# A change to a kernel

A Trainium2 kernel in raw Bass. Each change is traced through the code before it is run; then its result is given, and at the end why.

## The inputs

From the reference program:

~~~python
D_MODEL = 1024
BATCH = 1
SEQ = 512
DEPTH = 1
GRID_W = 64
CTX_LEN = 256
EPS = 1e-6
NA_HEADS = 8
HEAD_DIM = 64
NA_WIDTH = NA_HEADS * HEAD_DIM
NA_ROWS = 8
NA_COLS = 16
ROPE_THETA = 10000.0
SSD_HEADS = 8
SSD_HEAD_DIM = 64
SSD_WIDTH = SSD_HEADS * SSD_HEAD_DIM
SSD_GROUPS = 2
SSD_STATE = 128
SSD_CONV = 3
SSD_CHUNK = 128
GN = SSD_GROUPS * SSD_STATE
XBC_WIDTH = SSD_WIDTH + 2 * GN
MIX_WIDTH = NA_WIDTH + SSD_WIDTH
IN_WIDTH = 3 * NA_WIDTH + SSD_WIDTH + XBC_WIDTH + 2 * SSD_HEADS
D_FF = 2816
FFN_CONV = 3
N_MIXERS = 2
ATT_Q_HEADS = 16
ATT_KV_HEADS = 4
ATT_GROUP = ATT_Q_HEADS // ATT_KV_HEADS
ATT_HEAD_DIM = 64
WINDOW = 128
ATT_BLOCK = 128
REL_BUCKETS = 32
REL_MAX_DIST = 128
RET_HEADS = 4
RET_QK_DIM = D_MODEL // RET_HEADS
RET_V_DIM = 2 * RET_QK_DIM
RET_CHUNK = 128
ROPE_BASE = 10000.0
FFN_HIDDEN = -(-8 * D_MODEL // (3 * 256)) * 256
_drawn_inputs = setup_inputs
def setup_inputs(seed=0):
    out = dict(first_inputs(seed))
    for name, value in second_inputs(seed + 1).items():
        if name != "x":
            out[name + "_2"] = value
    return out
def setup_inputs(seed=0):
    import zlib
    import numpy as np
    out = dict(_drawn_inputs(seed))
    spreads = {}
    factors = {'ctx': 17.372,
     'rpb': 7.085,
     'ssd_conv_b': 8.0,
     'ssd_d': 8.0,
     'ffn_conv_b': 8.0,
     'att_sink_2': 8.0,
     'mix_norm_pre_2': 4.493,
     'mix_norm_post_2': 3.291,
     'ffn_norm_pre_2': 3.019,
     'ffn_norm_post_2': 4.415,
     'c_ctx': 5.075}
    for name, (base, spread) in spreads.items():
        noise = np.random.default_rng([zlib.crc32(name.encode()), seed]).standard_normal(out[name].shape)
        drawn = base * np.exp(spread * noise) if base else spread * noise
        out[name] = __import__('jax').numpy.asarray(drawn.astype(out[name].dtype))
    for name, factor in factors.items():
        out[name] = (out[name] * factor).astype(out[name].dtype)
    return out
~~~

## The kernel

This version passes the check below. Parts that the changes do not touch are left out, as marked.

~~~python
from contextlib import ExitStack
import concourse.bass as bass
import numpy as np
from concourse import mybir
ALU = mybir.AluOpType
ACT = mybir.ActivationFunctionType
F32 = mybir.dt.float32
F32R = mybir.dt.float32r
AX_X = mybir.AxisListType.X
P = 128
D = 1024
DC = D // P
S = 512
CTX = 256
ROWS = 8
# ... lines 16 to 21 left out
QH = 16
BUCKETS, MAX_DIST, WINDOW = 32, 128, 128
NEG = -1e30
BLK = 2048
B_IN, B_OUT, B_UP, B_DOWN = 0, 12, 16, 38
B_QKV, B_O, B_UP2, B_DOWN2, B_END = 49, 55, 59, 81, 92
# ... lines 28 to 33 left out
VARIANT = [0, 1, 1, 2]
# ... lines 35 to 48 left out
ARENA = 25088
A_HCTX, A_ACC1, A_VT, A_VCT, A_XSCT, A_BCT = 0, 2048, 6144, 8192, 9216, 10240
A_KT, A_KCT, A_X, A_XST, A_BT, A_CT, A_COS, A_SIN, A_TMP = 10752, 12800, 13824, 17920, 19968, 20992, 22016, 22528, 23040
A_QT, A_ZT = 13824, 15872
A_VCTX, A_VKEY, A_DTROW, A_XTOK, A_BTOK = 0, 2048, 22016, 6144, 22016
# ... lines 54 to 61 stand in the diff
    def __call__(self, ins):
        self.n += 1
        ins.then_inc(self.sem, 1)
        self.eng.wait_ge(self.sem, self.n + self.turn)
    def loop(self, i, per):
        self.turn, self.per, self.at = i * per, per, self.n
    def end(self, turns):
        assert self.n - self.at == self.per, (self.n - self.at, self.per)
        self.n, self.turn = self.at + self.per * turns, 0
def build(nc, T):
    es = ExitStack()
    with es:
        def sb(name, shape, dt=F32):
            return es.enter_context(nc.sbuf_tensor(name, shape, dt))
        def sem(name):
            return es.enter_context(nc.semaphore(name))
        ps = [es.enter_context(nc.psum_tensor(f"bank{i}", [P, 512], F32)) for i in range(8)]
# ... lines 79 to 81 left out
        h_hi = sb("h_hi", [P, DC, S], F32R)
        h_lo = sb("h_lo", [P, DC, S], F32R)
        ada = sb("ada_ring", [P, 2 * BLK])
        arena = sb("arena", [P, ARENA])
# ... lines 86 to 88 left out
        small = sb("small", [P, 1024])
        cdec = sb("chunk_decay", [P, 96])
        ysq_buf = sb("y_squares", [P, S])
        def view(tensor, at, *dims):
            v = tensor[:, at:at + int(np.prod(dims))]
            if len(dims) == 2:
                return v.rearrange("p (a b) -> p a b", b=dims[1])
# ... lines 96 to 101 stand in the diff
            return par[0:rows, PCOL[name][0]:PCOL[name][0] + PCOL[name][1]]
        def con_(name):
            return con[:, CCOL[name][0]:CCOL[name][0] + CCOL[name][1]]
        ident, trif, trib, ones = con_("ident"), con_("trif"), con_("trib"), con_("ones")
        conv = par_("conv").rearrange("p (t n) -> p t n", t=4)
        fconv = par_("fconv").rearrange("p (t n) -> p t n", t=4)
        silu_c, mod1, gain1 = view(small, 0, DC, 2), view(small, 16, 16, 2), view(small, 48, DC, 2)
        modb = view(small, 64, 32)
        gain2 = view(small, 96, DC)
        mod2 = view(small, 104, 48)
        silu_c2, gain3, gain4 = view(small, 152, DC), view(small, 160, DC), view(small, 168, DC)
        post1, post2 = view(small, 176, DC), view(small, 184, DC)
# ... lines 114 to 120 stand in the diff
        wend = view(small, 904, 2, 48)
        par_in, con_in, x_in, ctx_in, wdt_in, x_again, cs_in, con2_in = map(sem, (
            "par_in", "con_in", "x_in", "ctx_in", "wdt_in", "x_again", "cs_in", "con2_in"))
        raw_in = [sem(f"raw_in{s}") for s in range(2)]
        ada_in = [sem(f"ada_in{s}") for s in range(2)]
        row_in = [sem(f"row_in{s}") for s in range(4)]
        hi_done, lo_done = sem("hi_done"), sem("lo_done")
        half_used = sem("half_used")
        tile_free = sem("tile_free")
        z_done = sem("z_done")
        ctx_done, ctx_free = sem("ctx_done"), sem("ctx_free")
        silu_done, ada_used = sem("silu_done"), sem("ada_used")
        row_done, row_out, modt_done, mod_ready = sem("row_done"), sem("row_out"), sem("modt_done"), sem("mod_ready")
        dve_ch = sem("dve_chain")
        sq_done, sq_used, mean_done = sem("sq_done"), sem("sq_used"), sem("mean_done")
        xn_done, aff_done, h_low, hctx_ready = sem("xn_done"), sem("aff_done"), sem("h_low"), sem("hctx_ready")
        tap_done, tap_silu = sem("tap_done"), sem("tap_silu")
        dt_done, dt_act, dt_dve = sem("dt_done"), sem("dt_act"), sem("dt_dve")
        tr_done, tr_even, tr_odd = sem("tr_done"), sem("tr_even"), sem("tr_odd")
        col_done, modb_ready = sem("col_done"), sem("modb_ready")
        brow_done, brow_sb, brow_out = sem("brow_done"), sem("brow_sb"), sem("brow_out")
        bias_in, bias2_in = sem("bias_in"), sem("bias2_in")
        down_done, down_free = sem("down_done"), sem("down_free")
        g_hi, g_split = sem("g_hi"), sem("g_split")
        out_ready, out_done = sem("out_ready"), sem("out_done")
# ... lines 146 to 152 stand in the diff
        block = es.enter_context(nc.Block())
        row_slot = [ada[:, 0:BLK], ada[:, BLK:], A(A_ACC1, BLK), A(A_ACC1 + BLK, BLK)]
        X, XR, HC = A(A_X, DC, S), A(A_XR, DC, S), A(A_HCTX, DC, CTX)
        acc1, acc2 = A(A_ACC1, 4096), A(A_ACC2, 6144)
        HID, YN = A(A_HID, FC, S), A(A2_Y, DC, S)
        qT, kT, kcT, vT, vcT = A(A_QT, 4, S), A(A_KT, 4, S), A(A_KCT, 4, CTX), A(A_VT, 4, S), A(A_VCT, 4, CTX)
        xsT, xscT, bT, bcT, cT, zT = (A(A_XST, 4, S), A(A_XSCT, 4, CTX), A(A_BT, 2, S), A(A_BCT, 2, CTX),
# ... lines 160 to 162 left out
        mask = ada[:, 3072:3840].rearrange("p (v r c) -> p v r c", v=3, r=8)
# ... lines 164 to 167 left out
        def load_ada(eng, src, c, off=0):
            eng.wait_ge(ada_used, c - 1 + off)
            s = c % 2
            eng.dma_start(ada[:, s * BLK:(s + 1) * BLK], src).then_inc(ada_in[s], 16)
        def load_block(sp, b, off=0, wait_pe=False):
            if b >= 2 or not isinstance(off, int):
                sp.wait_ge(lo_done, (b - 1) + off)
# ... lines 175 to 178 left out
        def high(act, b, off=0):
            act.wait_ge(raw_in[b % 2], 16 * (b // 2 + 1) + off * 8)
# ... lines 181 to 183 left out
        def low(pool, b, off=0):
            pool.wait_ge(hi_done, b + 1 + off)
            if b >= 2:
                pool.wait_ge(half_used, 2 * (b - 1) + 2 * off)
            for q in range(4):
                part = slice(q * 512, q * 512 + 512)
                last = nc.gpsimd.tensor_tensor(w_lo[b % 2][:, part], w_raw[b % 2][:, part], w_hi[b % 2][:, part], ALU.subtract)
            last.then_inc(lo_done, 1)
        def chunk_products(b, ft, bank, k):
            hi, lo = (w[b % 2][:, :].rearrange("p (f k n) -> p f k n", f=2, k=DC) for w in (w_hi, w_lo))
# ... lines 194 to 196 left out
        def products(pe, b, ft, bank, off=0):
# ... lines 198 to 220 left out
        def down_products(pe, b, off, gslot, first, last_block):
            pe.wait_ge(lo_done, b + 1 + off)
            hi, lo = (w[b % 2][:, :].rearrange("p (k f n) -> p k f n", k=2, f=DC) for w in (w_hi, w_lo))
# ... lines 224 to 241 left out
        root_done, sink_ready, scale_done, scale_out, sqf_done, sqf_used, fold = map(sem, (
# ... lines 243 to 245 left out
        def squares(act, r, c, src, buf, n=S):
# ... lines 247 to 250 left out
        def add_squares(dve, r, c, buf, n=S):
# ... lines 252 to 262 left out
        def mean(pe, r, buf, bank, n=S):
# ... lines 264 to 268 left out
        def root(act, r, bank, n=S):
# ... lines 270 to 274 left out
        def spread(pe, r, bank, n=S, of=None):
# ... lines 276 to 280 left out
        def affine(act, m, gain, shift, xn, hb):
            for c in range(DC):
# ... lines 283 to 288 left out
                nc.scalar.activation(hb[:, c % 2, :], src, ACT.Identity, bias=shift(c),
                                     scale=gain(c)).then_inc(aff_done, 1)
        def normalise(dve, m, src, xn, hb, bank):
            for c in range(DC + 1):
# ... lines 293 to 297 left out
                if c >= 1:
                    dve.wait_ge(aff_done, 8 * m + c)
                    nc.vector.tensor_tensor(h_lo[:, c - 1, :], hb[:, (c - 1) % 2, :], h_hi[:, c - 1, :],
                                            ALU.subtract).then_inc(h_low, 1)
# ... lines 302 to 305 left out
        wdt_ready, hctx_scaled, xr_done, v2_done, v2_free, mod2_ready, wdt_h, vwin_ready = map(sem, (
            "wdt_ready", "hctx_scaled", "xr_done", "v2_done", "v2_free", "mod2_ready", "wdt_h", "vwin_ready"))
        F_OUT, F_UP, F_QKV, F_O, F_UP2 = 20, 28, 72, 84, 92
# ... lines 309 to 320 left out
        for c in range(0, 6, 2):
            src = [(bT, k * 128) if k < 4 else (bcT, (k - 4) * 128) for k in (c, c + 1)]
            TR.append(([v[:, f, at:at + 128] for v, at in src for f in range(2)],
                       btok[:, c:c + 2, :].rearrange("p a b -> p (a b)")))
        N_TR, TR_DT = len(TR), 11
        def unit1(u):
            hh, t = u // 4, u % 4
            pp = slice(64 * hh, 64 * hh + 64)
# ... lines 329 to 363 stand in the diff
            with pe.Fori(0, LOOPS) as i:
                def scores(u):
                    if u == 0:
                        pe.wait_ge(s["staged"], (i + 1) * a["staged"])
                    if u >= 3:
                        pe.wait_ge(s["probs"], i * U + u - 2)
                    for m, ((c0, c1), q, k) in enumerate(a["unit"](u)["prods"]):
                        if m == 0:
                            nc.tensor.matmul(ps[u % 3][:, c0:c1], a["unit"](u)["flip"], a["bias"](u, i), start=True, stop=False)
                        last = nc.tensor.matmul(ps[u % 3][:, c0:c1], q, k, start=m > 0, stop=True)
                    last.then_inc(s["scores"], 1)
                def turn(u):
                    pe.wait_ge(s["probs"], i * U + u + 1)
                    if u >= 2:
                        pe.wait_ge(s["ptout"], i * U + u - 1)
                    for kb in range(a["unit"](u)["n"]):
                        part = slice(kb * 128, (kb + 1) * 128)
                        last = nc.tensor.transpose(ps[3 + u % 2][:, part], a["prob"][:, u % 3, part], ident)
                    last.then_inc(s["ptr"], 1)
                def weigh(u):
                    n = a["unit"](u)["n"]
                    pe.wait_ge(s["ptout"], i * U + u + 1)
                    if u % 4 == 0 and u >= 8:
                        pe.wait_ge(s["ofree"], i * (U // 4) + u // 4 - 1)
                    for kb in range(n):
                        last = nc.tensor.matmul(ps[5 + u // 4 % 2][:, 64 * (u % 4):64 * (u % 4) + 64],
                                                a["pt"][:, u % 2, kb * 128:(kb + 1) * 128],
                                                a["v"](u, kb, i), start=kb == 0, stop=kb == n - 1)
                    last.then_inc(s["outs"], 1)
                def back(pair):
                    pe.wait_ge(s["ofree"], i * (U // 4) + 2 * pair + 2)
                    for t in range(4):
                        last = nc.tensor.transpose(ps[7][:, t * 128:(t + 1) * 128], a["otok"][:, t, :], ident)
                    last.then_inc(s["otr"], 1)
                for u in range(U + 4):
# ... lines 399 to 406 left out
                    if u == U + 3:
                        back(U // 8 - 1)
        def attention_act(act, a):
            s, U, NP = a["s"], a["U"], a["U"] // 8
            with act.Fori(0, LOOPS) as i:
                def probs(u):
                    w = a["unit"](u)["width"]
# ... lines 414 to 422 stand in the diff
                    w = a["unit"](u)["width"]
                    act.wait_ge(s["ptr"], i * U + u + 1)
                    if u >= 2:
                        act.wait_ge(s["outs"], i * U + u - 1)
                    nc.scalar.activation(a["pt"][:, u % 2, 0:w], ps[3 + u % 2][:, 0:w], ACT.Copy).then_inc(s["ptout"], 1)
                for u in range(U + 4):
                    if 2 <= u < U + 2:
                        out(u - 2)
                    if u < U:
                        probs(u)
                    if u >= 4 and (u - 4) % 8 == 7:
                        pair = (u - 4) // 8
                        act.wait_ge(s["otr"], i * NP + pair + 1)
                        dst, src = a["place"](h_hi, i, pair)
                        nc.scalar.activation(dst, src, ACT.Copy).then_inc(s["ohi"], 1)
# ... lines 438 to 471 stand in the diff
                    if u >= 4 and u % 4 == 3:
                        free((u - 4) // 4)
                        if (u - 4) % 8 == 7:
                            pair = (u - 4) // 8
                            dve.wait_ge(s["ohi"], i * NP + pair + 1)
                            dst, src = a["place"](h_lo, i, pair)
# ... lines 478 to 483 stand in the diff
        x_dt = [A(A_XDT + 512 * u, 512) for u in range(4)]
        c_exp = [A(A_CS + 1024 * u, 8, 128) for u in range(4)]
        cbm = [A(A_CB + 512 * u, 4, 128) for u in range(2)]
        ex = [A(A_E + 1024 * u, 8, 128) for u in range(2)]
        y_root = small[:, 1004:1008]
# ... lines 489 to 498 left out
        def ssd_pool():
            pool = nc.gpsimd
            pool.wait_ge(at1["outs"], 32)
# ... lines 502 to 523 left out
        def ssd_pe(pe):
# ... lines 525 to 550 left out
            def outputs(c):
# ... lines 552 to 555 left out
                for h in range(HEADS):
                    hp, hh = h // 2, h % 2
# ... lines 558 to 684 left out
        def _(sp):
# ... lines 686 to 722 left out
            def stage_pair(i):
                for dst, src in ((A(A_QST, 512), qT), (A(A_KST, 512), kT), (kcst, kcT)):
                    sp.dma_start(dst, src[:, bass.ds(i, 1), :].rearrange("p a n -> p (a n)")).then_inc(at1["staged"], 16)
            stage_pair(0)
            with sp.Fori(0, LOOPS - 1) as i:
                sp.wait_ge(at1["scores"], (i + 1) * 8)
# ... lines 729 to 743 left out
            src = bass.AP(tensor=brow_dram.tensor, offset=0, ap=[[1, P], [512, QH], [1, 384]])
            sp.wait_ge(brow_out, 16)
            sp.dma_start(A(A2_BIAS, QH, 384), src).then_inc(bias2_in, 16)
            with sp.Fori(0, 3) as i:
# ... lines 748 to 763 stand in the diff
            load_block(sp, 91)
            for c in range(DC):
                sp.wait_ge(out_odd if c % 2 else out_ready, c // 2 + 1)
# ... lines 767 to 769 left out
        def _(pool):
            def lows(b0, blocks):
                with pool.Fori(0, blocks // 2) as i:
                    low(pool, b0, 2 * i)
                    low(pool, b0 + 1, 2 * i)
# ... lines 775 to 778 left out
            lows(B_OUT + 2, 36)
            for f in range(DC):
                pool.wait_ge(sqf_done, f + 1)
                if f == 0:
                    nc.gpsimd.tensor_copy(SQF[:, 2, :], SQF[:, 0, :]).then_inc(sqf_used, 1)
# ... lines 784 to 791 stand in the diff
                    nc.gpsimd.tensor_tensor(XR[:, f, :], XR[:, f, :], YN[:, f, :], ALU.add).then_inc(done, 1)
            odd_sums(0, xr_odd)
            low(pool, 61)
            lows(62, 30)
            odd_sums(8, out_odd)
        @block.tensor
        def _(pe):
# ... lines 799 to 857 left out
            pe.wait_ge(tile_free, 20)
            pe.wait_ge(tap_silu, 14)
            for k, (srcs, _) in enumerate(TR):
# ... lines 861 to 875 left out
                for m, src in enumerate(srcs):
                    last = nc.tensor.transpose(ps[k % 4][:, m * 128:(m + 1) * 128], src, ident)
                last.then_inc(tr_done, 1)
            pe.wait_ge(tr_even, (N_TR + 1) // 2)
            pe.wait_ge(tr_odd, N_TR // 2)
# ... lines 881 to 887 stand in the diff
                    for n in range(4):
                        pe.wait_ge(tile_free, f0 + n - 3 + 4 * i)
                        products(pe, b0 + n // 2, n % 2, ps[n], 2 * i)
# ... lines 891 to 908 left out
            for k in range(4, DC):
                pe.wait_ge(sd["lo"], k - 3)
# ... lines 911 to 921 left out
            pe.wait_ge(tile_free, F_UP)
            lead(pe, B_UP, 8)
            rest(B_UP, F_UP, 11)
            pe.wait_ge(tile_free, F_QKV)
# ... lines 926 to 937 left out
            spread(pe, 3, 5, of=both_scale).then_inc(scale_out, 1)
            spread(pe, 3, 6).then_inc(scale_out, 1)
            pe.wait_ge(mod2_ready, 1)
            lead(pe, B_QKV, 16)
            rest(B_QKV, F_QKV, 3)
            pe.wait_ge(tile_free, F_QKV + 4)
# ... lines 944 to 956 stand in the diff
            for f in range(DC):
                pe.wait_ge(sq_done, 40 + f + 1)
                for t in range(4):
                    last = nc.tensor.matmul(ps[5][:, t:t + 1], SQ2[:, f % 2, t * P:(t + 1) * P], con_("mean")[:, 0:1],
# ... lines 961 to 965 left out
            pe.wait_ge(tile_free, F_UP2)
            lead(pe, B_UP2, 24)
            rest(B_UP2, F_UP2, 11)
            pe.wait_ge(tile_free, F_UP2 + 44)
# ... lines 970 to 973 left out
        def _(act):
            act.wait_ge(par_in, 16)
            nc.scalar.activation(silu_c, par_("cvec").rearrange("p (a b) -> p a b", b=2), ACT.Silu).then_inc(silu_done, 1)
            nc.scalar.activation(silu_c2, par_("c2"), ACT.Silu).then_inc(silu_done, 1)
# ... lines 978 to 997 left out
            for c in range(DC):
                nc.scalar.activation(HC[:, c, :], HC[:, c, :], ACT.Identity, bias=mod1[:, c, 1:2],
                                     scale=gain1[:, c, 1:2]).then_inc(hctx_ready, 1)
            taps = 0
            for n, (kind, j) in enumerate(KINDS):
                if 5 <= n < 19:
                    load_ada(act, T["ada1"][n + 5], n + 5)
                if kind in ("xs", "b", "c"):
# ... lines 1006 to 1009 left out
                    for dst, src, buf, made, summed in todo:
# ... lines 1011 to 1014 left out
                        nc.scalar.activation(buf, src, ACT.Identity, bias=conv[:, 3, m:m + 1],
                                             scale=conv[:, 1, m:m + 1]).then_inc(tap_done, 1)
                        act.wait_ge(summed, n + 1)
                        nc.scalar.activation(dst[:, j, :], buf, ACT.Silu).then_inc(tap_silu, 1)
                if kind == "z" and j == 0:
                    act.wait_ge(dt_done, 1)
                    act.wait_ge(tile_free, 20)
                    nc.scalar.activation(dtrow[0][:, 0:S], ps[6][0:16, :], ACT.Identity, bias=par_("dtb", 16))
                    nc.scalar.activation(dtrow[0][:, S:], ps[7][0:16, 0:CTX], ACT.Identity, bias=par_("dtb", 16)).then_inc(dt_act, 1)
                    nc.scalar.activation(neg_a, par_("alog", 16), ACT.Exp).then_inc(dt_act, 1)
                    act.wait_ge(dt_dve, 1)
                    nc.scalar.activation(dtrow[1], dtrow[1], ACT.Exp).then_inc(dt_act, 1)
# ... lines 1027 to 1034 left out
                    high(act, n // 2 + 2)
            for k in range(0, N_TR, 2):
                act.wait_ge(tr_done, k + 1)
                nc.scalar.activation(TR[k][1], ps[k % 4][:, 0:512], ACT.Copy).then_inc(tr_even, 1)
# ... lines 1039 to 1045 stand in the diff
                    for u in range(2):
                        act.wait_ge(tile_free, f0 + 2 * u - 2 + 4 * i)
                        act.wait_ge(half_used, 2 * b0 + 2 * u + 1 + 4 * i)
                        if taps0 is not None:
                            j = 2 * i + u
                            nc.scalar.activation(HB2[:, u, :], ps[2 * u][:, :], ACT.Identity, bias=fconv[:, 3, bass.ds(j, 1)],
                                                 scale=fconv[:, 1, bass.ds(j, 1)]).then_inc(tap_done, 1)
                            act.wait_ge(tile_free, f0 + 2 * u + 1 + 4 * i)
# ... lines 1054 to 1057 left out
            def hidden_high(b0, t, off=0):
                act.wait_ge(half_used, 2 * b0 + (2 * (t - 1) if t >= 2 else 0) + 2 * off)
                src = HID[:, bass.ds(2 * t + 2 * off, 2), :]
                nc.scalar.activation(h_hi[:, 2 * (t % 2):2 * (t % 2) + 2, :], src, ACT.Copy).then_inc(g_hi, 1)
            def down_act(b0, f_end):
                hidden_high(b0, 0)
                hidden_high(b0, 1)
                act.wait_ge(tile_free, f_end)
# ... lines 1066 to 1071 left out
            for n in range(8):
                act.wait_ge(tile_free, F_OUT + n + 1)
# ... lines 1074 to 1082 left out
            for f in range(DC):
# ... lines 1084 to 1089 left out
                nc.scalar.activation(SQF[:, f % 2, :], XR[:, f, :], ACT.Square, scale=par_("final")[:, f:f + 1]).then_inc(sqf_done, 1)
            root(act, 3, 4)
            act.wait_ge(fold, 2)
            nc.scalar.activation(f_root, fcol, ACT.Sqrt, bias=con_("eps")).then_inc(fold, 1)
            act.wait_ge(mod2_ready, 1)
# ... lines 1095 to 1101 stand in the diff
                if n % 2:
                    high(act, B_O + n // 2 + 2)
            root(act, 4, 4)
# ... lines 1105 to 1119 left out
        def _(dve):
            link = Chain(dve, dve_ch)
# ... lines 1122 to 1175 left out
            def rope(src, dst, scale):
                nc.vector.scalar_tensor_tensor(out=tmp[:, 0, :], in0=src[:, :], scalar=scale, in1=cosT, op0=ALU.mult, op1=ALU.mult)
                for q in range(4):
                    to, of = slice(32 * q, 32 * q + 32), slice(32 * (q ^ 1), 32 * (q ^ 1) + 32)
# ... lines 1180 to 1188 left out
            for n, (kind, j) in enumerate(KINDS):
                if kind == "z":
                    break
                bank, cbank = ps[n % 4], ps[4 + n % 2][:, 0:CTX]
# ... lines 1193 to 1262 left out
            for d in range(2):
                w = wend[:, d, :].rearrange("p (c h) -> p c h", c=6)
                last = nc.vector.tensor_tensor(w, w, dtok[:, :, 8 * d:8 * d + 8], ALU.mult)
# ... lines 1266 to 1272 stand in the diff
                dve.wait_ge(half_used, 2 * B_OUT + n + 1)
                nc.vector.scalar_tensor_tensor(out=XR[:, n, :], in0=ps[n % 4][:, :], scalar=modb[:, n:n + 1], in1=XR[:, n, :],
                                               op0=ALU.mult, op1=ALU.add).then_inc(tile_free, 1)
# ... lines 1276 to 1279 left out
            with dve.Fori(0, 11) as i:
                link.loop(i, 2 * 8)
                for u in range(2):
# ... lines 1283 to 1288 left out
                    nc.vector.tensor_tensor(HID[:, bass.ds(j, 1), :].rearrange("p a n -> p (a n)"), HB2[:, u, :], ps[2 * u + 1][:, :],
                                            ALU.mult).then_inc(tile_free, 1)
                link.end(11)
            def hidden_low(g0, t, off=0):
                dve.wait_ge(g_hi, g0 + t + 1 + off)
                part = slice(2 * (t % 2), 2 * (t % 2) + 2)
                nc.vector.tensor_tensor(h_lo[:, part, :], HID[:, bass.ds(2 * t + 2 * off, 2), :], h_hi[:, part, :],
                                        ALU.subtract).then_inc(g_split, 1)
# ... lines 1297 to 1307 left out
            for f in range(DC):
                dve.wait_ge(*((down_done, f + 1) if f < DC - 1 else (half_used, 2 * B_QKV)))
                nc.vector.scalar_tensor_tensor(out=XR[:, f, :], in0=ps[f][:, :], scalar=modb[:, 24 + f:25 + f], in1=XR[:, f, :],
                                               op0=ALU.mult, op1=ALU.add).then_inc(down_free, 1)
# ... lines 1312 to 1320 left out
            nc.vector.tensor_tensor(post2, mod2[:, 40:48], par_("ffnpost"), ALU.mult).then_inc(mod2_ready, 1)
# ... lines 1322 to 1332 left out
            for f in range(DC):
                nc.vector.scalar_tensor_tensor(out=XR[:, f, :], in0=XR[:, f, :], scalar=par_("final")[:, f:f + 1], in1=ps[6][:, :],
                                               op0=ALU.mult, op1=ALU.mult).then_inc(xr_done, 1)
            for n in range(12):
# ... lines 1337 to 1355 stand in the diff
                add_squares(dve, 4, n, SQ2)
            def add_normed(r, bank, post, done):
                for f in range(DC):
                    nc.vector.scalar_tensor_tensor(out=YN[:, f, :], in0=YN[:, f, :], scalar=post[:, f:f + 1], in1=ps[bank][:, :],
                                                   op0=ALU.mult, op1=ALU.mult).then_inc(yn_done, 1)
                    if f % 2 == 0:
                        dve.wait_ge(yn_done, 8 * (r // 5) + f + 1)
                        nc.vector.tensor_tensor(XR[:, f, :], XR[:, f, :], YN[:, f, :], ALU.add).then_inc(done, 1)
# ... lines 1364 to 1369 left out
            with dve.Fori(0, 11) as i:
                for u in range(2):
                    dve.wait_ge(tap_silu, 36 + u + 1 + 2 * i)
                    dve.wait_ge(half_used, 2 * B_UP2 + 2 * u + 2 + 4 * i)
                    nc.vector.tensor_tensor(HID[:, bass.ds(2 * i + u, 1), :].rearrange("p a n -> p (a n)"), HB2[:, u, :],
                                            ps[2 * u + 1][:, :], ALU.mult).then_inc(tile_free, 2)
# ... lines 1376 to 1393 left out
def constants():
# ... lines 1395 to 1401 left out
    mask = np.zeros((P, 3, 8, 32), f32)
    for t in range(4):
# ... lines 1404 to 1407 left out
        mask[:, VARIANT[t]] = np.where(np.tile(inside, (8, 1)), 0.0, NEG).astype(f32)[:, None, :]
# ... lines 1409 to 1419 left out
def kernel(**inputs):
# ... lines 1421 to 1460 left out
    for name, v in p.items():
        at, n = PCOL[name]
# ... lines 1463 to 1465 left out
    con, mask, cs, con2 = constants()
# ... lines 1467 to 1479 left out
~~~

## The check

Each version is built for the chip and then run in the instruction-level simulator with its race detector on. The run must end, and the outputs must be finite and agree with the reference within bounds. A version can fail by a data race, a semaphore race, a deadlock, NaN or inf, wrong values, a read of memory that it has not written, or a refusal by the build. The simulator fills memory that was never written with NaN and refuses most reads of bytes that still belong to an earlier tile.

## Change 1, to the kernel above

~~~diff
--- before.py
+++ after.py
@@ -54,8 +54,7 @@
 A_QST, A_KST, A_PROB, A_PT, A_OTOK = 1024, 1536, 9216, 23552, 24576
 A_HIN, A_XW, A_STATE, A_XDT, A_CS, A_CB, A_E = 2048, 0, 1024, 0, 10240, 14336, 22016
 A_XR, A_HID, A_ACC2, A_T, A_SQ = 0, 4096, 15360, 21504, 23552
-A2_Q, A2_K, A2_VT, A2_VTOK, A2_BIAS, A2_QST, A2_KST = 4096, 8192, 10240, 11264, 12288, 18432, 19456
-A2_PROB, A2_PT, A2_OTOK, A2_Y = 19968, 21504, 22528, 4096
+A2_Q, A2_K, A2_BIAS, A2_PROB, A2_PT, A2_Y = 4096, 8192, 12288, 18432, 21504, 4096
 class Chain:
     def __init__(self, eng, sem):
         self.eng, self.sem, self.n, self.turn = eng, sem, 0, 0
@@ -96,6 +95,8 @@
             if len(dims) == 3:
                 return v.rearrange("p (a b c) -> p a b c", b=dims[1], c=dims[2])
             return v
+        def view4(tensor, at, a, b, c):
+            return tensor[:, at:at + a * b * c].rearrange("p (a b c) -> p a b c", b=b, c=c)
         def A(at, *dims):
             return view(arena, at, *dims)
         def par_(name, rows=P):
@@ -114,7 +115,7 @@
         neg_max, row_sum, row_inv, sink_e = (view(small, 192 + 16 * k, 16) for k in range(4))
         kcst = view(small, 256, CTX)
         neg_a = small[0:16, 512:513]
-        sink_now = small[:, 514:518]
+        neg_sink, sink_in = view(small, 192 + 64, 16), view(small, 192 + 80, 16)
         dtok = view(small, 520, 6, 32)
         cscol = view(small, 712, 2, 48)
         tmp48 = view(small, 808, 2, 48)
@@ -146,7 +147,8 @@
         yn_done, xr_odd, out_odd = sem("yn_done"), sem("xr_odd"), sem("out_odd")
         names = ("staged", "scores", "nmax", "probs", "ptr", "ptout", "outs", "ofree", "otr", "ohi", "olo")
         at1 = {n: sem(f"att1_{n}") for n in names}
-        at2 = {n: sem(f"att2_{n}") for n in names}
+        at2 = {n: sem(f"att2_{n}") for n in ("zero", "flip", "bias", "scores", "nmax", "probs", "sinkin", "sinke", "rinv", "norm",
+                                              "ptr", "pt_act", "pt_dve", "pv", "ohi", "olo")}
         sd = {n: sem(f"ssd_{n}") for n in ("tr", "tok", "cs", "col", "wend", "xw", "st", "stf", "cb", "cbf", "bc",
                                            "dmin", "dexp", "e", "bcf", "m", "y", "yf", "yz", "sq", "mean", "root", "yn", "hi", "lo")}
         brow_dram = nc.dram_tensor("bias_rows", (16, 512), F32, kind="Internal").ap()
@@ -329,35 +331,17 @@
             q = A(A_QST, 512)[pp, t * 128:(t + 1) * 128]
             prods = [((0, 256), q, tokens(A(A_KST, 512)[pp], KEY_COL[t], 32)), ((256, 512), q, kcst[pp])]
             return dict(hh=hh, t=t, prods=prods, n=4, width=512, flip=con_("flip16"))
-        def unit2(u):
-            hq, t = u // 4, u % 4
-            pp = slice(64 * (hq % 2), 64 * (hq % 2) + 64)
-            lo, hi = max(t - 1, 0), min(t + 1, 3) + 1
-            q = A(A2_QST, 2, 512)[pp, hq // 2, t * 128:(t + 1) * 128]
-            prods = [((0, 128 * (hi - lo)), q, A(A2_KST, 512)[pp, lo * 128:hi * 128])]
-            return dict(hh=hq % 2, t=t, prods=prods, n=hi - lo, width=128 * (hi - lo), lo=lo, hq=hq,
-                        flip=con_("flip"))
         def v1(u, kb, i):
             col = bass.ds(i * 128 + 64 * (u // 4), 64)
             return vkey[:, 2 * (u % 4) + kb, col] if kb < 2 else vctx[:, kb - 2, col]
-        def v2(u, kb, i):
-            return A(A2_VTOK, 4, 256)[:, unit2(u)["lo"] + kb, bass.ds(i * 64, 64)]
         def place1(buf, i, pair):
             dst = buf[:, bass.ds(i, 1), :].rearrange("p a (r t c) -> p (a t) r c", r=ROWS, t=4)
             return dst, ps[7][:, :].rearrange("p (t r c) -> p t r c", t=4, r=ROWS)
-        def place2(buf, i, pair):
-            return buf[:, bass.ds(i * 2 + pair, 1), :].rearrange("p a n -> p (a n)"), ps[7][:, :]
         def bias1(u, i):
             at = VAR_AT[VARIANT[u % 4]]
             return bias_w[:, :, bass.ds(i * 2 + u // 4, 1), at:at + 32].rearrange("p r a c -> p (r a) c")
-        def bias2(u, i):
-            d = unit2(u)
-            add = A(A2_BIAS, QH, 384)[:, bass.ds(i * 4 + d["hq"], 1), (1 - (d["t"] - d["lo"])) * 128:]
-            return add[:, :, 0:d["width"]].rearrange("p a n -> p (a n)")
-        ATT = {1: dict(s=at1, U=8, unit=unit1, v=v1, place=place1, bias=bias1, sink=None, staged=48,
-                       prob=A(A_PROB, 3, 512), pt=A(A_PT, 2, 512), otok=A(A_OTOK, 4, 128)),
-               2: dict(s=at2, U=16, unit=unit2, v=v2, place=place2, bias=bias2, sink=par_("sink"), staged=32,
-                       prob=A(A2_PROB, 3, 512), pt=A(A2_PT, 2, 512), otok=A(A2_OTOK, 4, 128))}
+        ATT1 = dict(s=at1, U=8, unit=unit1, v=v1, place=place1, bias=bias1, staged=48,
+                    prob=A(A_PROB, 3, 512), pt=A(A_PT, 2, 512), otok=A(A_OTOK, 4, 128))
         LOOPS = 4
         def attention_pe(pe, a):
             s, U = a["s"], a["U"]
@@ -414,9 +398,6 @@
                     act.wait_ge(s["nmax"], i * U + u + 1)
                     if u >= 3:
                         act.wait_ge(s["ptr"], i * U + u - 2)
-                    if a["sink"] is not None and u % 4 == 3:
-                        nc.scalar.activation(sink_e[:, u - 3:u + 1], neg_max[:, u - 3:u + 1], ACT.Exp,
-                                             bias=sink_now[:, u // 4:u // 4 + 1])
                     nc.scalar.activation(a["prob"][:, u % 3, 0:w], ps[u % 3][:, 0:w], ACT.Exp,
                                          bias=neg_max[:, u:u + 1], accum_out=row_sum[:, u:u + 1]).then_inc(s["probs"], 1)
                 def out(u):
@@ -438,34 +419,23 @@
         def attention_dve(dve, link, a):
             s, U, NP = a["s"], a["U"], a["U"] // 8
             with dve.Fori(0, LOOPS) as i:
-                link.loop(i, U + U // 2 if a["sink"] is not None else U + U // 4)
+                link.loop(i, U + U // 4)
                 def top(u):
                     w = a["unit"](u)["width"]
                     dve.wait_ge(s["scores"], i * U + u + 1)
-                    if a["sink"] is None:
-                        out = ps[u % 3][:, 0:256].rearrange("p (r c) -> p r c", r=ROWS)
-                        link(nc.vector.tensor_tensor(out, out, mask[:, VARIANT[u % 4]], ALU.add))
-                        nc.vector.tensor_reduce(neg_max[:, u:u + 1], ps[u % 3][:, 0:w], AX_X, ALU.max,
-                                                negate=True).then_inc(s["nmax"], 1)
-                    else:
-                        link(nc.vector.tensor_reduce(neg_max[:, u:u + 1], ps[u % 3][:, 0:w], AX_X, ALU.max))
-                        nc.vector.tensor_scalar(neg_max[:, u:u + 1], neg_max[:, u:u + 1],
-                                                sink_now[:, u // 4:u // 4 + 1], -1.0, ALU.max,
-                                                ALU.mult).then_inc(s["nmax"], 1)
+                    out = ps[u % 3][:, 0:256].rearrange("p (r c) -> p r c", r=ROWS)
+                    link(nc.vector.tensor_tensor(out, out, mask[:, VARIANT[u % 4]], ALU.add))
+                    nc.vector.tensor_reduce(neg_max[:, u:u + 1], ps[u % 3][:, 0:w], AX_X, ALU.max,
+                                            negate=True).then_inc(s["nmax"], 1)
                 def free(h):
                     four = slice(4 * h, 4 * h + 4)
                     dve.wait_ge(s["probs"], i * U + 4 * h + 4)
-                    if a["sink"] is not None:
-                        link(nc.vector.tensor_tensor(row_sum[:, four], row_sum[:, four], sink_e[:, four], ALU.add))
                     link(nc.vector.reciprocal(row_inv[:, four], row_sum[:, four]))
                     dve.wait_ge(s["outs"], i * U + 4 * h + 4)
                     nc.vector.tensor_tensor(a["otok"][:, :, 64 * (h % 2):64 * (h % 2) + 64],
                                             ps[5 + h % 2][:, 0:256].rearrange("p (t n) -> p t n", t=4),
                                             row_inv[:, four].unsqueeze(2).to_broadcast([P, 4, 64]), ALU.mult)\
                         .then_inc(s["ofree"], 1)
-                if a["sink"] is not None:
-                    nc.vector.tensor_copy(sink_now, a["sink"][:, bass.ds(i * 4, 4)]).then_inc(sink_ready, 1)
-                    dve.wait_ge(sink_ready, i + 1)
                 for u in range(U + 4):
                     if u < U:
                         top(u)
@@ -478,6 +448,157 @@
                             nc.vector.tensor_tensor(dst, src, a["place"](h_hi, i, pair)[0], ALU.subtract)\
                                 .then_inc(s["olo"], 1)
                 link.end(LOOPS)
+        NG = 16
+        q2, k2, b2 = A(A2_Q, 8, 512), view4(arena, A2_K, 4, 2, 512), A(A2_BIAS, QH, 384)
+        prob2, pt2 = A(A2_PROB, 8, 384), view4(arena, A2_PT, 2, 3, 512)
+        vt2, vtok2 = view(ada, 0, 2, 512), view4(ada, 1024, 4, 4, 128)
+        def span2(G):
+            g, t = G // 4, G % 4
+            lo, hi = max(t - 1, 0), min(t + 1, 3) + 1
+            return g, t, lo, hi
+        def heads2(bank, odd):
+            return bank[64 * odd:64 * odd + 64, :].rearrange("p (a b n) -> p a b n", a=2, b=2)[:, :, odd, :]
+        def attention2_pe(pe):
+            s = at2
+            for h in range(QH):
+                if h >= 2:
+                    pe.wait_ge(s["bias"], h - 1)
+                nc.tensor.matmul(ps[6 + h % 2][:, 0:384], con_("flip"), b2[:, h, :], start=True, stop=True).then_inc(s["flip"], 1)
+            def scores(G, hq):
+                g, t, lo, hi = span2(G)
+                u = 4 * G + hq
+                if u >= 3:
+                    pe.wait_ge(s["probs"], u - 2)
+                nc.tensor.matmul(ps[u % 3][:, 0:128 * (hi - lo)], q2[:, 2 * g + hq // 2, t * 128:(t + 1) * 128],
+                                 k2[:, g, hq % 2, lo * 128:hi * 128], start=True, stop=True).then_inc(s["scores"], 1)
+            def turn(G, hq):
+                g, t, lo, hi = span2(G)
+                u = 4 * G + hq
+                pe.wait_ge(s["norm"], u + 1)
+                if hq == 1 and G:
+                    pe.wait_ge(s["pt_dve"], G)
+                elif u >= 2:
+                    pe.wait_ge(s["pt_act"], 3 * ((u - 2) // 4) + (u - 2) % 4 + 1)
+                for kb in range(hi - lo):
+                    part = slice(kb * 128, (kb + 1) * 128)
+                    last = nc.tensor.transpose(ps[3 + u % 2][:, part], prob2[:, u % 8, part], ident)
+                last.then_inc(s["ptr"], 1)
+            def weigh(G):
+                g, t, lo, hi = span2(G)
+                pe.wait_ge(s["pt_act"], 3 * G + 3)
+                pe.wait_ge(s["pt_dve"], G + 1)
+                if G >= 2:
+                    pe.wait_ge(s["olo"], 2 * (G - 1))
+                for kb in range(hi - lo):
+                    last = nc.tensor.matmul(ps[5 + G % 2][:, :], vtok2[:, lo + kb, g, :], pt2[:, G % 2, kb, :],
+                                            start=kb == 0, stop=kb == hi - lo - 1)
+                last.then_inc(s["pv"], 1)
+            pe.wait_ge(s["bias"], QH)
+            for G in range(NG + 2):
+                if G < NG:
+                    scores(G, 0)
+                    scores(G, 1)
+                if G >= 2:
+                    weigh(G - 2)
+                if G < NG:
+                    scores(G, 2)
+                    scores(G, 3)
+                if 1 <= G <= NG:
+                    for hq in range(4):
+                        turn(G - 1, hq)
+        def attention2_act(act):
+            s = at2
+            for h in range(QH):
+                act.wait_ge(s["flip"], h + 1)
+                nc.scalar.activation(b2[:, h, :], ps[6 + h % 2][:, 0:384], ACT.Copy).then_inc(s["bias"], 1)
+            def exp(G, hq):
+                g, t, lo, hi = span2(G)
+                u = 4 * G + hq
+                act.wait_ge(s["nmax"], u + 1)
+                if u >= 8:
+                    act.wait_ge(s["ptr"], u - 7)
+                w = 128 * (hi - lo)
+                nc.scalar.activation(prob2[:, u % 8, 0:w], ps[u % 3][:, 0:w], ACT.Exp, scale=-1.0, bias=neg_max[:, u % 16:u % 16 + 1],
+                                     accum_out=row_sum[:, u % 16:u % 16 + 1]).then_inc(s["probs"], 1)
+            def copy(G, hq):
+                g, t, lo, hi = span2(G)
+                u = 4 * G + hq
+                act.wait_ge(s["ptr"], u + 1)
+                if G >= 2:
+                    act.wait_ge(s["pv"], G - 1)
+                n = hi - lo
+                nc.scalar.activation(pt2[:, G % 2, 0:n, hq * 128:(hq + 1) * 128],
+                                     ps[3 + u % 2][:, 0:128 * n].rearrange("p (k q) -> p k q", k=n), ACT.Copy).then_inc(s["pt_act"], 1)
+            def out_high(G):
+                g, t, lo, hi = span2(G)
+                act.wait_ge(s["pv"], G + 1)
+                for odd in range(2):
+                    nc.scalar.activation(h_hi[64 * odd:64 * odd + 64, 2 * g:2 * g + 2, t * 128:(t + 1) * 128],
+                                         heads2(ps[5 + G % 2], odd), ACT.Copy).then_inc(s["ohi"], 1)
+            for G in range(NG + 2):
+                four = slice(4 * (G % 4), 4 * (G % 4) + 4)
+                if G < NG:
+                    for hq in range(4):
+                        exp(G, hq)
+                    act.wait_ge(s["sinkin"], G + 1)
+                    nc.scalar.activation(sink_e[:, four], sink_in[:, four], ACT.Exp).then_inc(s["sinke"], 1)
+                if G >= 2:
+                    out_high(G - 2)
+                if 1 <= G <= NG:
+                    for hq in range(3):
+                        copy(G - 1, hq)
+        def attention2_dve(dve, link):
+            s = at2
+            link(nc.vector.tensor_scalar(neg_sink, par_("sink"), -1.0, None, ALU.mult))
+            dve.wait_ge(s["bias"], QH)
+            def top(G, hq):
+                g, t, lo, hi = span2(G)
+                u, w, off = 4 * G + hq, 128 * (hi - lo), (1 - (t - lo)) * 128
+                dve.wait_ge(s["scores"], u + 1)
+                h = 4 * g + hq
+                nc.vector.tensor_tensor_reduce(out=ps[u % 3][:, 0:w], in0=ps[u % 3][:, 0:w], in1=b2[:, h, off:off + w], scale=-1.0,
+                                               scalar=neg_sink[:, h:h + 1], op0=ALU.add, op1=ALU.min,
+                                               accum_out=neg_max[:, u % 16:u % 16 + 1]).then_inc(s["nmax"], 1)
+            def out_low(G):
+                g, t, lo, hi = span2(G)
+                for odd in range(2):
+                    dve.wait_ge(s["ohi"], 2 * G + odd + 1)
+                    to = (slice(64 * odd, 64 * odd + 64), slice(2 * g, 2 * g + 2), slice(t * 128, (t + 1) * 128))
+                    nc.vector.tensor_tensor(h_lo[to], heads2(ps[5 + G % 2], odd), h_hi[to], ALU.subtract).then_inc(s["olo"], 1)
+            def copy(G):
+                g, t, lo, hi = span2(G)
+                u, n = 4 * G + 3, hi - lo
+                dve.wait_ge(s["ptr"], u + 1)
+                if G >= 2:
+                    dve.wait_ge(s["pv"], G - 1)
+                nc.vector.tensor_copy(pt2[:, G % 2, 0:n, 384:512],
+                                      ps[3 + u % 2][:, 0:128 * n].rearrange("p (k q) -> p k q", k=n)).then_inc(s["pt_dve"], 1)
+            for G in range(NG + 2):
+                four = slice(4 * (G % 4), 4 * (G % 4) + 4)
+                if G < NG:
+                    g = G // 4
+                    for hq in range(4):
+                        top(G, hq)
+                    dve.wait_ge(s["nmax"], 4 * G + 4)
+                    nc.vector.tensor_tensor(sink_in[:, four], neg_max[:, four], par_("sink")[:, 4 * g:4 * g + 4], ALU.add)\
+                        .then_inc(s["sinkin"], 1)
+                if G >= 2:
+                    out_low(G - 2)
+                if G < NG:
+                    dve.wait_ge(s["sinke"], G + 1)
+                    link(nc.vector.tensor_tensor(row_sum[:, four], row_sum[:, four], sink_e[:, four], ALU.add))
+                    nc.vector.reciprocal(row_inv[:, four], row_sum[:, four]).then_inc(s["rinv"], 1)
+                if 1 <= G <= NG:
+                    copy(G - 1)
+        def attention2_pool(pool):
+            s = at2
+            for G in range(NG):
+                g, t, lo, hi = span2(G)
+                pool.wait_ge(s["rinv"], G + 1)
+                for hq in range(4):
+                    u, w = 4 * G + hq, 128 * (hi - lo)
+                    nc.gpsimd.tensor_scalar(prob2[:, u % 8, 0:w], prob2[:, u % 8, 0:w], row_inv[:, u % 16:u % 16 + 1], 1.0,
+                                            ALU.mult, ALU.mult).then_inc(s["norm"], 1)
         hin = A(A_HIN, 8, 512)
         state0, xw = A(A_STATE, 2, 512), A(A_XW, 2, 512)
         decay = [view(ada, 1024 * u, 8, 128) for u in range(4)]
@@ -748,16 +869,7 @@
                 for u in range(2):
                     load_block(sp, 51 + u, 2 * i)
             load_block(sp, 57)
-            sp.wait_ge(tile_free, F_O)
-            def stage_group(i):
-                sp.dma_start(A(A2_QST, 2, 512), A(A2_Q, 8, 512)[:, bass.ds(i * 2, 2), :]).then_inc(at2["staged"], 16)
-                sp.dma_start(A(A2_KST, 512), A(A2_K, 4, 512)[:, bass.ds(i, 1), :].rearrange("p a n -> p (a n)"))\
-                    .then_inc(at2["staged"], 16)
-            stage_group(0)
             load_block(sp, 58)
-            with sp.Fori(0, LOOPS - 1) as i:
-                sp.wait_ge(at2["scores"], (i + 1) * 16)
-                stage_group(i + 1)
             with sp.Fori(0, 16) as i:
                 for u in range(2):
                     load_block(sp, 59 + u, 2 * i)
@@ -784,8 +896,11 @@
                 else:
                     pool.wait_ge(sqf_used, f)
                     nc.gpsimd.tensor_tensor(SQF[:, 2, :], SQF[:, 2, :], SQF[:, f % 2, :], ALU.add).then_inc(sqf_used, 1)
-            lows(B_O - 5, 10)
-            low(pool, 60)
+            nc.gpsimd.memset(A(A2_K, 4096), 0.0).then_inc(at2["zero"], 1)
+            lows(B_O - 5, 6)
+            low(pool, B_O + 1)
+            attention2_pool(pool)
+            lows(B_O + 2, 4)
             def odd_sums(base, done):
                 for f in range(1, DC, 2):
                     pool.wait_ge(yn_done, base + f + 1)
@@ -881,7 +996,7 @@
             pe.wait_ge(sd["wend"], 3)
             pe.wait_ge(modb_ready, 1)
             pe.wait_ge(bias_in, 16 * 9)
-            attention_pe(pe, ATT[1])
+            attention_pe(pe, ATT1)
             ssd_pe(pe)
             def tiles(b0, f0, turns):
                 with pe.Fori(0, turns) as i:
@@ -944,13 +1059,13 @@
             for t in range(4):
                 for f in range(2):
                     at = (t % 2) * 256 + f * 128
-                    last = nc.tensor.transpose(ps[4 + t // 2][:, at:at + 128], A(A2_VT, 2, 512)[:, f, t * 128:(t + 1) * 128], ident)
+                    last = nc.tensor.transpose(ps[4 + t // 2][:, at:at + 128], vt2[:, f, t * 128:(t + 1) * 128], ident)
             last.then_inc(v2_done, 1)
-            pe.wait_ge(v2_free, 2)
+            pe.wait_ge(v2_free, 4)
             pe.wait_ge(tile_free, F_O)
             pe.wait_ge(bias2_in, 16)
-            attention_pe(pe, ATT[2])
-            pe.wait_ge(at2["olo"], 8)
+            attention2_pe(pe)
+            pe.wait_ge(at2["olo"], 2 * NG)
             tiles(B_O, F_O, 2)
             mean(pe, 4, SQ2, 4)
             spread(pe, 4, 4).then_inc(scale_out, 1)
@@ -1039,7 +1154,7 @@
             act.wait_ge(sd["col"], 1)
             nc.scalar.activation(wend, tmp48, ACT.Exp).then_inc(sd["wend"], 1)
             nc.scalar.activation(cdec[:, :], ps[6][:, 96:192], ACT.Exp).then_inc(sd["wend"], 1)
-            attention_act(act, ATT[1])
+            attention_act(act, ATT1)
             ssd_act(act)
             def glu(b0, f0, taps0, silu0):
                 with act.Fori(0, 11) as i:
@@ -1095,7 +1210,7 @@
             affine(act, 2, lambda c: gain3[:, c:c + 1], lambda c: mod2[:, c:c + 1], XN2, HB2)
             for b in range(B_QKV, B_O):
                 high(act, b + 2)
-            attention_act(act, ATT[2])
+            attention2_act(act)
             for n in range(8):
                 act.wait_ge(tile_free, F_O + n + 1)
                 squares(act, 4, n, YN[:, n, :], SQ2)
@@ -1266,7 +1381,7 @@
             last.then_inc(sd["wend"], 1)
             dve.wait_ge(sd["wend"], 3)
             dve.wait_ge(bias_in, 16 * 9)
-            attention_dve(dve, link, ATT[1])
+            attention_dve(dve, link, ATT1)
             ssd_dve(dve, link)
             dve.wait_ge(x_again, 16)
             for n in range(8):
@@ -1337,19 +1452,21 @@
                 dve.wait_ge(half_used, 2 * B_QKV + n + 1)
                 bank = ps[n % 4]
                 if n < 2:
+                    dve.wait_ge(at2["zero"], 1)
                     for k in range(4):
                         to, of = slice(64 * (k % 2), 64 * (k % 2) + 64), slice(64 * (k // 2), 64 * (k // 2) + 64)
-                        last = nc.vector.tensor_copy(A(A2_K, 4, 512)[to, 2 * n + k // 2, :], bank[of, :])
+                        last = nc.vector.tensor_copy(k2[to, 2 * n + k // 2, k % 2, :], bank[of, :])
                 elif n < 4:
-                    last = nc.vector.tensor_copy(A(A2_VT, 2, 512)[:, n - 2, :], bank[:, :])
+                    last = nc.vector.tensor_copy(vt2[:, n - 2, :], bank[:, :])
                 else:
-                    last = nc.vector.tensor_scalar(A(A2_Q, 8, 512)[:, n - 4, :], bank[:, :], 0.125, None, ALU.mult)
+                    last = nc.vector.tensor_scalar(q2[:, n - 4, :], bank[:, :], 0.125, None, ALU.mult)
                 last.then_inc(tile_free, 1)
             dve.wait_ge(v2_done, 1)
-            for t in range(2):
-                nc.vector.tensor_copy(A(A2_VTOK, 4, 256)[:, 2 * t:2 * t + 2, :],
-                                      ps[4 + t][:, :].rearrange("p (a n) -> p a n", a=2)).then_inc(v2_free, 1)
-            attention_dve(dve, link, ATT[2])
+            for t in range(4):
+                src = ps[4 + t // 2][:, 256 * (t % 2):256 * (t % 2) + 256].rearrange("p (g n) -> p g n", g=4)
+                nc.vector.tensor_copy(vtok2[:, t].rearrange("p g (b n) -> p g b n", b=2),
+                                      src.unsqueeze(2).to_broadcast([P, 4, 2, 64])).then_inc(v2_free, 1)
+            attention2_dve(dve, link)
             for n in range(8):
                 dve.wait_ge(half_used, 2 * B_O + n + 1)
                 nc.vector.tensor_copy(YN[:, n, :], ps[n % 4][:, :]).then_inc(tile_free, 1)
~~~

### Trace

1. The diff in order.
   - Constants: A2_Q 4096, A2_K 8192, A2_BIAS 12288, A2_PROB 18432, A2_PT 21504; staging, VT, VTOK and OTOK go.
   - `view4` is added. `sink_now` gives way to `neg_sink` at small 256..271 and `sink_in` at 272..287.
   - at2 gets sixteen semaphores. unit2, v2, place2, bias2 and the sink branches leave the shared attention.
   - New PE, ACT, DVE and Pool routines use banks 0-2 for scores, 3-4 for transposes, 5-6 for weighted sums and 6-7 for the flip. vt2 and vtok2 lie in `ada`.
   - SP loses staging. Pool memsets K and runs its attention between its low splits. PE, ACT and DVE call sites change; K is written block-wise and V duplicated.

2. Space. q2 takes 4096..8191. k2 is 4·2·512=4096, so 8192..12287. b2 is 16·384=6144, so 12288..18431. prob2 is 8·384=3072, so 18432..21503. pt2 is 2·3·512=3072, so 21504..24575, below 25088. vt2 takes ada 0..1023 and vtok2 1024..3071; the mask begins at 3072. Small 256..287 lies in `kcst`, which only first-layer attention reads. No new ranges overlap each other.

3. Could the K memset hit live HID (4096..15359)? Pool passes `sqf_done` 8 first. Those squares follow the down projection, whose last `down_free` waits `half_used` 2*B_QKV, after all hidden halves are consumed. DVE waits `at2["zero"]` before its first K copy. Closed. pt2 reaches A_SQ at 23552, but PE's first-layer means precede its attention. Definitions of XN2, HB2 and SQ2 are left out; nothing printed puts a live one there.

4. K layout. n=0, k=1 writes `k2[64:128,0,1,:]` from rows 0..63, which is KV head 0; k=2 writes `k2[0:64,1,0,:]` from rows 64..127, head 1. The other halves are zero. Query chunk 2g+hq//2 against `k2[:, g, hq % 2]` therefore contracts only the correct head. Last group: g=3, hq=3 gives chunk 7, upper half. Correct.

5. V layout. Each token block's 256 columns split into g=4 by n=64, broadcast to b=2. `v2_free` rises four times and PE waits 4. The weighted output carries the 64 dimensions in both halves. `heads2` selects b=odd, a=0..1, landing in chunk 2g+a at partition 64·odd, which is head 4g+2a+odd. Correct.

6. Bias flip. h=2 waits `bias` 1, h=15 waits 14: the copy of h-2 has freed the bank. ACT overwrites b2[h] only after `flip` h+1. PE reads b2 after `bias2_in` 16; DVE and scores wait `bias` 16. Bank 6's former reader, DVE's final scaling, precedes `tile_free` F_O. Closed.

7. Does the fused reduction give the maximum? As its arguments read, it writes -(score+bias) and folds min from -sink, hence -max(score, sink). Exp with scale -1 gives exp(s-max). `sink_in` is neg_max+sink, so the sink term is exp(sink-max). The one PSUM tensor input meets the Trainium skill's PSUM page rule of at most one; output is fp32. `neg_sink` is completed by `link`. At t=0, lo=0, off=128, width 256; at t=1, off=0, width 384; at t=3, lo=2, off=0, width 256. Same slices as the deleted bias2.

8. Slots. scores(u) waits probs u-2, meaning exp u-3, correct for three banks. exp(8) waits ptr 1, exp(63) waits 56: unit u-8 has been transposed. neg_max and row_sum reuse after sixteen units: top(G+4) follows the reciprocal of G on DVE, and ACT's next row_sum write follows that top's increment. row_inv reuse at G+4 follows sinke G+5, behind exp(G+4), which waits a transpose of G+2, behind Pool's norm of that group. Closed.

9. Transpose banks. u=4 waits pt_act 3, unit 2. u=5 waits pt_dve 1, unit 3. u=6 waits pt_act 4, unit 4. u=63 waits pt_act 47, unit 61. Each waits exactly unit u-2. pt2 reuse: copy(2) waits pv 1. weigh(2) waits olo 2, both halves of group 0. All match.

10. Could ACT and DVE collide in output bank 5 or 6? DVE's odd=0 read follows the first ohi and may overlap ACT's odd=1 read. They occupy partitions 0..63 and 64..127. The Trainium skill's PSUM page says different quadrants of one bank run clean. The next PE write waits olo. The same-half pair is ordered by ohi.

11. Row-sum completion: DVE waits sinke rather than probs. ScalarE is strict FIFO by the skill's TensorE page, and the sinke exponential is issued after the four exps; beyond queue order, sinke is itself an activation's completion increment. Pool inherits it through rinv. Completion order of ACT rests on that in-order datapath; the kernel's `dtrow` pair increments only on its second activation likewise. A residual risk, small.

12. Deadlock, middle trip G=5. PE issues scores 20,21, weigh(3), scores 22,23, turn(4). weigh(3) needs pt_act 12 and pt_dve 4, issued by ACT and DVE in their trip 4. ACT exp(23) needs ptr 16, turn(3), issued in PE trip 4. ACT out_high(3) needs pv 4, already before scores 22. turn(4)'s third transpose needs ACT copy(4,0), later in ACT trip 5, which itself needs only the first transpose. DVE copy(4) comes after rinv 6. First trips have no back waits on olo or pv; trips 16 and 17 drain weigh 14, 15 and copy 15.

13. Pool and weights. Lows cover 50..55, then 56, attention, 57..60, then 61. low(56) needs half_used 110, block 54, finished before attention; hi_done 57 comes from ACT's high(56) before attention. SP's 58 needs lo_done 57, met by low(56). PE's B_O tiles start with 55 and 56 split. low(57) waits half_used 112, after attention, as PE reaches it. No cycle.

14. h_hi and h_lo are overwritten only after pv, behind all QKV products on PE; the output products wait olo 32. YN over q2 waits half_used past 2*B_O, after scores. Semaphore growth is five names.

15. Weighing: every counter matches its slot, and layouts agree. The riskiest new access is the shared output-bank read, closed by `dve.wait_ge(s["ohi"], 2 * G + odd + 1)` and the quadrant split. What remains is the builder's exact treatment of the fused reduction and unseen tensor placements. The forecast is a pass.

Verdict before the run: it passes the check (chance of passing: 80 in 100).

### Result

The version passed the check. It also gave the right result on a Trainium2 chip.

## Why change 1 passed

A near version failed with a data race:

~~~text
RaceCondition: Serialization hazard (Pool instruction with Q7 core 4 writing SBUF partitions 64-79 then Pool instruction with Q7 core 0 writing SBUF partitions 64-79): the earlier instruction is Pool instruction #243 and engine Pool is only synchronized with Pool instructions through #242 when the current instruction issues; two Q7 cores both reading, or both writing, the same 16 SBUF partitions at the same time can corrupt data and hang the Pool engine (seen on trn2 hardware). Make the Pool engine wait for the earlier instruction's completion before it issues the current one.
Earlier instruction:
[cut]
~~~

From that version to this one:

~~~diff
--- before.py
+++ after.py
@@ -465,5 +465,4 @@
                     pe.wait_ge(s["bias"], h - 1)
                 nc.tensor.matmul(ps[6 + h % 2][:, 0:384], con_("flip"), b2[:, h, :], start=True, stop=True).then_inc(s["flip"], 1)
-            pe.wait_ge(s["zero"], 1)
             def scores(G, hq):
                 g, t, lo, hi = span2(G)
@@ -898,6 +897,5 @@
                     pool.wait_ge(sqf_used, f)
                     nc.gpsimd.tensor_tensor(SQF[:, 2, :], SQF[:, 2, :], SQF[:, f % 2, :], ALU.add).then_inc(sqf_used, 1)
-            nc.gpsimd.memset(k2[0:64, :, 1, :], 0.0)
-            nc.gpsimd.memset(k2[64:128, :, 0, :], 0.0).then_inc(at2["zero"], 1)
+            nc.gpsimd.memset(A(A2_K, 4096), 0.0).then_inc(at2["zero"], 1)
             lows(B_O - 5, 6)
             low(pool, B_O + 1)
@@ -1455,4 +1453,5 @@
                 bank = ps[n % 4]
                 if n < 2:
+                    dve.wait_ge(at2["zero"], 1)
                     for k in range(4):
                         to, of = slice(64 * (k % 2), 64 * (k % 2) + 64), slice(64 * (k // 2), 64 * (k // 2) + 64)
~~~

The fragile place is the new Pool write that zeroes K. The start-partition count is a settled fact; the missing barrier is in the Trainium skill's GPSIMD page, and the hazard is in the message.

The near version zeroed the halves apart. In `nc.gpsimd.memset(k2[64:128, :, 0, :], 0.0)` core 0 writes partitions 64-79. In a full-width instruction core 4 writes them. The message reports that pair, with Pool synchronized only through #242. Instruction #243 is likely the last full-width `SQF` add, since no Pool wait stands between it and the memsets.

`nc.gpsimd.memset(A(A2_K, 4096), 0.0).then_inc(at2["zero"], 1)` starts at partition 0 and spans all 128, as the neighbouring `SQF` and low-split operands appear to, so each core keeps its own 16 partitions. This memset also covers the halves that DVE fills, so it must land first: `dve.wait_ge(at2["zero"], 1)` stands before the K copies. PE's scores follow those copies through `pe.wait_ge(tile_free, F_O)`.

The trace in hindsight. The forecast was right. Step 3 came nearest: it placed the memset after HID's last use and found DVE's wait on `zero`. No step asked which Q7 core writes which partitions in neighbouring Pool instructions, and step 15 named the shared output bank as the riskiest access, so the danger shown by the near version was left unexamined. The result settles the doubts of steps 7 and 11 as far as this program needs: with the fused reduction the outputs are right, and waiting on `sinke` suffices for the row sums. Step 3 rested partly on left-out definitions of XN2, HB2 and SQ2 and on the unseen placement of PE's means.

To carry over. If a memset is widened over bytes that another engine fills, check that this engine waits for it.
